# Gate broadcast as split float32r matmuls, and a new order for the layer-1 attention loop and its output-projection prefetch

A Trainium2 kernel in Tile, reviewed for correctness before it was run.

## The reference

~~~python
import math
import jax, jax.numpy as jnp
from jax import lax
import numpy as np
D_MODEL = 1024
BATCH = 1
SEQ = 1024
DEPTH = 2
N_MIXERS = 2
Q_BLOCK = 128
EPS = 1e-6
POS_OFFSET_MAX = 4096
MLA_HEADS = 16
MLA_NOPE = 64
MLA_ROPE = 32
MLA_V = 64
MLA_Q_RANK = 384
MLA_KV_RANK = 256
ROPE_BASE = 10000.0
MLA_GATE = MLA_HEADS * MLA_V
MLA_IN = MLA_Q_RANK + MLA_KV_RANK + MLA_ROPE + MLA_GATE
DIFF_HD = 64
DIFF_HEADS = D_MODEL // (2 * DIFF_HD)
DIFF_W = DIFF_HEADS * 2 * DIFF_HD
DIFF_IN = 4 * DIFF_W
N_MLA = (DEPTH + 1) // 2
N_DIFF = DEPTH // 2
kernel_name = "hybrid_mla_diffattn_adaln_encoder"
def rmsnorm(x, g):
    xf = x.astype(jnp.float32)
    y = xf * lax.rsqrt(jnp.mean(xf * xf, axis=-1, keepdims=True) + EPS)
    return (y * g.astype(jnp.float32)).astype(x.dtype)
def blockwise(fn, *arrs):
    b, s = arrs[0].shape[:2]
    nb = s // Q_BLOCK
    blocks = tuple(a.reshape((b, nb, Q_BLOCK) + a.shape[2:]).swapaxes(0, 1) for a in arrs)
    out = lax.map(fn, blocks)
    return out.swapaxes(0, 1).reshape((b, s) + out.shape[3:])
def rope_tables(positions):
    inv = ROPE_BASE ** (-jnp.arange(0, MLA_ROPE, 2, dtype=jnp.float32) / MLA_ROPE)
    ang = positions.astype(jnp.float32)[..., None] * inv
    return jnp.cos(ang), jnp.sin(ang)
def apply_rope(x, cos, sin):
    half = x.shape[-1] // 2
    x1, x2 = x[..., :half], x[..., half:]
    cos = cos.astype(x.dtype)
    sin = sin.astype(x.dtype)
    return jnp.concatenate([x1 * cos - x2 * sin, x1 * sin + x2 * cos], axis=-1)
def mla_mixer(h, positions, w_in, q_norm_g, w_q_up, kv_norm_g, w_kv_up, w_o):
    b, s, _ = h.shape
    proj = h @ w_in
    o1 = MLA_Q_RANK
    o2 = o1 + MLA_KV_RANK
    o3 = o2 + MLA_ROPE
    q_lat, kv_lat, k_rope, gate = proj[..., :o1], proj[..., o1:o2], proj[..., o2:o3], proj[..., o3:]
    q = (rmsnorm(q_lat, q_norm_g) @ w_q_up).reshape(b, s, MLA_HEADS, MLA_NOPE + MLA_ROPE)
    kv = (rmsnorm(kv_lat, kv_norm_g) @ w_kv_up).reshape(b, s, MLA_HEADS, MLA_NOPE + MLA_V)
    k_nope, v = kv[..., :MLA_NOPE], kv[..., MLA_NOPE:]
    cos, sin = rope_tables(positions)
    scale = (MLA_NOPE + MLA_ROPE) ** -0.5
    q_nope = q[..., :MLA_NOPE] * scale
    q_rope = apply_rope(q[..., MLA_NOPE:], cos[:, :, None], sin[:, :, None]) * scale
    k_rope = apply_rope(k_rope, cos, sin)
    def block(args):
        qn, qr = args
        sc = (jnp.einsum('bqhd,bkhd->bhqk', qn, k_nope)
              + jnp.einsum('bqhd,bkd->bhqk', qr, k_rope))
        p = jax.nn.softmax(sc.astype(jnp.float32), axis=-1)
        return jnp.einsum('bhqk,bkhd->bqhd', p.astype(v.dtype), v)
    o = blockwise(block, q_nope, q_rope)
    return (o.reshape(b, s, MLA_GATE) * jax.nn.silu(gate)) @ w_o
def diff_mixer(h, positions, w_in, lq1, lk1, lq2, lk2, head_g, w_o, lambda_init):
    b, s, _ = h.shape
    proj = h @ w_in
    q, k, v, gate = (proj[..., i * DIFF_W:(i + 1) * DIFF_W] for i in range(4))
    q = q.reshape(b, s, DIFF_HEADS, 2, DIFF_HD) * (DIFF_HD ** -0.5)
    k = k.reshape(b, s, DIFF_HEADS, 2, DIFF_HD)
    v = v.reshape(b, s, DIFF_HEADS, 2 * DIFF_HD)
    lam = (jnp.exp(jnp.sum(lq1.astype(jnp.float32) * lk1.astype(jnp.float32)))
           - jnp.exp(jnp.sum(lq2.astype(jnp.float32) * lk2.astype(jnp.float32)))
           + lambda_init)
    slopes = jnp.exp2(-8.0 * jnp.arange(1, DIFF_HEADS + 1, dtype=jnp.float32) / DIFF_HEADS)
    def block(args):
        qb, pb = args
        sc = jnp.einsum('bqhcd,bkhcd->bhcqk', qb, k).astype(jnp.float32)
        dist = jnp.abs(pb[:, :, None] - positions[:, None, :]).astype(jnp.float32)
        bias = -slopes[None, :, None, None, None] * dist[:, None, None]
        p = jax.nn.softmax(sc + bias, axis=-1)
        a = p[:, :, 0] - lam * p[:, :, 1]
        return jnp.einsum('bhqk,bkhd->bqhd', a.astype(v.dtype), v)
    o = blockwise(block, q, positions)
    o = rmsnorm(o, head_g) * (1.0 - lambda_init)
    return (o.reshape(b, s, DIFF_W) * jax.nn.silu(gate)) @ w_o
def setup_inputs(seed: int = 0) -> dict:
    key = jax.random.key(seed)
    ks = jax.random.split(key, 24)
    f32 = jnp.float32
    D = D_MODEL
    def nrm(k, shape, fan_in):
        return jax.random.normal(k, shape, f32) * (fan_in ** -0.5)
    def gain(k, shape):
        return 1.0 + 0.02 * jax.random.normal(k, shape, f32)
    x = jax.random.normal(ks[0], (BATCH, SEQ, D), f32)
    c = jax.random.normal(ks[1], (BATCH, D), f32)
    offs = jax.random.randint(ks[2], (BATCH, 1), 0, POS_OFFSET_MAX, dtype=jnp.int32)
    positions = (offs + jnp.arange(SEQ, dtype=jnp.int32)[None, :]).astype(jnp.int32)
    return {
        "x": x,
        "c": c,
        "positions": positions,
        "ada_w": nrm(ks[3], (DEPTH, D, 3 * D), D),
        "ada_b": 0.02 * jax.random.normal(ks[4], (DEPTH, 3 * D), f32),
        "norm_g": gain(ks[5], (DEPTH, D)),
        "mla_w_in": nrm(ks[6], (N_MLA, D, MLA_IN), D),
        "mla_q_norm_g": gain(ks[7], (N_MLA, MLA_Q_RANK)),
        "mla_w_q_up": nrm(ks[8], (N_MLA, MLA_Q_RANK, MLA_HEADS * (MLA_NOPE + MLA_ROPE)), MLA_Q_RANK),
        "mla_kv_norm_g": gain(ks[9], (N_MLA, MLA_KV_RANK)),
        "mla_w_kv_up": nrm(ks[10], (N_MLA, MLA_KV_RANK, MLA_HEADS * (MLA_NOPE + MLA_V)), MLA_KV_RANK),
        "mla_w_o": nrm(ks[11], (N_MLA, MLA_GATE, D), MLA_GATE),
        "diff_w_in": nrm(ks[12], (N_DIFF, D, DIFF_IN), D),
        "diff_lq1": 0.1 * jax.random.normal(ks[13], (N_DIFF, DIFF_HD), f32),
        "diff_lk1": 0.1 * jax.random.normal(ks[14], (N_DIFF, DIFF_HD), f32),
        "diff_lq2": 0.1 * jax.random.normal(ks[15], (N_DIFF, DIFF_HD), f32),
        "diff_lk2": 0.1 * jax.random.normal(ks[16], (N_DIFF, DIFF_HD), f32),
        "diff_head_g": gain(ks[17], (N_DIFF, 2 * DIFF_HD)),
        "diff_w_o": nrm(ks[18], (N_DIFF, DIFF_W, D), DIFF_W),
        "final_g": gain(ks[19], (D,)),
    }
def reference(x, c, positions, ada_w, ada_b, norm_g,
              mla_w_in, mla_q_norm_g, mla_w_q_up, mla_kv_norm_g, mla_w_kv_up, mla_w_o,
              diff_w_in, diff_lq1, diff_lk1, diff_lq2, diff_lk2, diff_head_g, diff_w_o,
              final_g):
    c_act = jax.nn.silu(c)
    for i in range(DEPTH):
        mod = c_act @ ada_w[i] + ada_b[i]
        shift, scale, gate = mod[:, :D_MODEL], mod[:, D_MODEL:2 * D_MODEL], mod[:, 2 * D_MODEL:]
        h = rmsnorm(x, norm_g[i]) * (1.0 + scale[:, None, :]) + shift[:, None, :]
        j = i // N_MIXERS
        if i % N_MIXERS == 0:
            y = mla_mixer(h, positions, mla_w_in[j], mla_q_norm_g[j], mla_w_q_up[j],
                          mla_kv_norm_g[j], mla_w_kv_up[j], mla_w_o[j])
        else:
            lambda_init = 0.8 - 0.6 * math.exp(-0.3 * i)
            y = diff_mixer(h, positions, diff_w_in[j], diff_lq1[j], diff_lk1[j],
                           diff_lq2[j], diff_lk2[j], diff_head_g[j], diff_w_o[j], lambda_init)
        x = x + gate[:, None, :] * y
    return rmsnorm(x, final_g)
_drawn_inputs = setup_inputs
def setup_inputs(seed=0):
    import zlib
    import numpy as np
    out = dict(_drawn_inputs(seed))
    spreads = {}
    factors = {'ada_b': 2.768,
     'norm_g': 5.533,
     'mla_q_norm_g': 8.0,
     'mla_kv_norm_g': 8.0,
     'diff_lq1': 3.784,
     'diff_lk1': 5.814,
     'diff_lq2': 3.726,
     'diff_lk2': 5.218,
     'diff_head_g': 8.0,
     'final_g': 2.822}
    for name, (base, spread) in spreads.items():
        noise = np.random.default_rng([zlib.crc32(name.encode()), seed]).standard_normal(out[name].shape)
        drawn = base * np.exp(spread * noise) if base else spread * noise
        out[name] = __import__('jax').numpy.asarray(drawn.astype(out[name].dtype))
    for name, factor in factors.items():
        out[name] = (out[name] * factor).astype(out[name].dtype)
    return out
~~~

## The kernel before

This version passed the check below.

Parts that the change does not touch are left out, as marked.

~~~python
import math
from contextlib import ExitStack
import concourse.bass as bass
import concourse.tile as tile
from concourse import mybir
from concourse.masks import make_identity
F32 = mybir.dt.float32
F32R = mybir.dt.float32r
I32 = mybir.dt.int32
AF = mybir.ActivationFunctionType
ALU = mybir.AluOpType
AX = mybir.AxisListType
PSUM = bass.MemoryType.PSUM
DRAM = bass.MemoryType.DRAM
P = 128
D = 1024
NT = D // P
EPS = 1e-6
NPAGES = 49
AHEAD = 2
QR, KVR, ROPE = 384, 256, 32
LAT = QR + KVR + ROPE
# ... lines 23 to 26 left out
LINIT = 0.8 - 0.6 * math.exp(-0.3)
INV_FREQ = [
# ... lines 29 to 36 left out
ROUND = 1.5 * 2.0 ** 23
# ... lines 38 to 46 left out
def body(tc, x, c, positions, ada_w, ada_b, norm_g, mla_w_in, mla_q_norm_g, mla_w_q_up,
# ... lines 48 to 51 left out
    with ctx:
        const = ctx.enter_context(tc.tile_pool(name="const", bufs=1))
        pgp = ctx.enter_context(tc.tile_pool(name="pages", bufs=NPAGES))
        col = ctx.enter_context(tc.tile_pool(name="col", bufs=1))
        psp = ctx.enter_context(tc.tile_pool(name="ps", bufs=2, space=PSUM))
        drp = ctx.enter_context(tc.tile_pool(name="dr", bufs=1, space=DRAM))
# ... lines 58 to 62 left out
        def page(shape=(P, D), dt=F32, name="pg"):
            return pgp.tile(list(shape), dt, tag="pg", name=nm(name))
        def S_():
            return psp.tile([P, 2, 512], F32, tag="S", name=nm("S"))
        def T_():
            return psp.tile([P, 512], F32, tag="T", name=nm("T"))
        def A_():
            return psp.tile([P, 512], F32, tag="A", name=nm("A"))
        def cl(n, tag, bufs=2, dt=F32):
            return col.tile([P, n], dt, tag=tag, bufs=bufs, name=nm(tag))
        def cst(shape, name, dt=F32):
            return const.tile(list(shape), dt, name=name)
        V, A, G, T = nc.vector, nc.scalar, nc.gpsimd, nc.tensor
        f = lambda ap: ap.bitcast(F32)
        def hi(eng, o, i):
            if eng == "A":
                A.activation(o, i, AF.Copy)
            elif eng == "V":
                V.tensor_copy(o, i)
            else:
                G.tensor_scalar(o, i, 1.0, 1.0, op0=ALU.mult, op1=ALU.mult)
        def lo(eng, o, i, h):
            (V if eng == "V" else G).tensor_tensor(o, i, f(h), op=ALU.subtract)
        def rsqrt_steps(v, y, t):
# ... lines 87 to 97 left out
        def rsqrt(v, n):
            y, t = cl(n, f"rsy{n}"), cl(n, f"rst{n}")
            for _ in rsqrt_steps(v, y, t):
                pass
            return y
        def mm3(ps, pairs, lh, ll, rh, rl):
            n = len(pairs)
            for i, k in enumerate(pairs):
                T.matmul(ps, lh(k), rh(k), start=i == 0, stop=False)
                T.matmul(ps, lh(k), rl(k), start=False, stop=False)
                T.matmul(ps, ll(k), rh(k), start=False, stop=i == n - 1)
        class Rows:
            def __init__(self, name):
                self.name = name
                self.t = {}
            def alloc(self, hf, js=range(4)):
                for j in js:
                    for z in range(2):
                        self.t[z, hf, j] = page((P, 2, 512), F32R, self.name)
            def half(self, z, k, hf):
                return self.t[z, hf, k // 2][:, k % 2, :]
            def tile(self, z, k, st):
                return self.half(z, k, st // 4)[:, (st % 4) * P:(st % 4 + 1) * P]
        ident = cst([P, P], "ident")
        make_identity(nc, ident)
        ones = cst([P, P], "ones")
        junk = cst([P, D], "junk", mybir.dt.bfloat16)
        G.memset(ones, 1.0)
        MAN = {mybir.EngineType.Activation, mybir.EngineType.DVE, mybir.EngineType.Pool}
        sc = page((P, 8, P), name="scratch")
        crow, ce, rows, pfl = sc[0:8, 0], sc[0:8, 1], sc[0:72, 2], sc[0:8, 3:6]
        pi = page((P, 3, P), I32, "scratch")
        prow, pint = pi[0:8, 0], pi[0:8, 1:3]
        cT, colsT, posT = cst([P, 8], "cT"), cst([P, 72], "colsT"), cst([P, 24], "posT")
        gq, gkv, hg = colsT[:, 64:67], colsT[:, 67:69], colsT[:, 69:70]
        ng = [colsT[:, 8 * i:8 * i + 8] for i in range(2)]
        ab = [colsT[:, 16 + 24 * i:16 + 24 * i + 16] for i in range(2)]
        def small_loads():
            R = lambda ap: ap.rearrange("(k p) -> k p", p=P)
            for o, i in ((crow, R(c[0])), (rows[0:16, :], R(norm_g.rearrange("a b -> (a b)"))),
                         (rows[16:64, :], R(ada_b.rearrange("a b -> (a b)"))), (rows[64:67, :], R(mla_q_norm_g[0])),
                         (rows[67:69, :], R(mla_kv_norm_g[0])), (rows[69:70, :], diff_head_g[0:1, :]),
                         (prow, R(positions[0]))):
                nc.sync.dma_start(o, i)
                yield 1
        def c_columns():
            A.activation(ce, crow, AF.Tanh, scale=0.5)
            V.tensor_scalar(ce, ce, 0.5, 0.5, op0=ALU.mult, op1=ALU.add)
            V.tensor_tensor(ce, ce, crow, op=ALU.mult)
            tp = T_()
            T.transpose(tp[:, 0:8], ce, ident[0:8, 0:8])
            V.tensor_copy(cT, tp[:, 0:8])
# ... lines 150 to 154 left out
        def small_columns():
            tp = T_()
            T.transpose(tp[:, 0:70], rows[0:70, :], ident[0:70, 0:70])
            A.activation(colsT[:, 0:70], tp[:, 0:70], AF.Copy)
            A.activation(hg, hg, AF.Copy, scale=1.0 - LINIT)
            tp = T_()
            for j in range(3):
                T.transpose(tp[:, j * 8:j * 8 + 8], pfl[:, j, :], ident[0:8, 0:8])
            A.activation(posT, tp[:, 0:24], AF.Copy)
        def norm_rows(src, e):
            ss = cl(4, "ss")
# ... lines 166 to 168 left out
        def norm_scale(src, ss, e):
# ... lines 170 to 172 left out
            for j in range(4):
                (V if e[j % len(e)] == "V" else G).tensor_scalar(src[j], src[j], r[:, j:j + 1], 1.0, op0=ALU.mult, op1=ALU.mult)
        def transpose4(xn, kt, ps=T_):
            tp = ps()
            for j in range(4):
                T.transpose(tp[:, j * P:(j + 1) * P], xn[j][:, kt * P:(kt + 1) * P], ident)
            return tp
        def ada_acc(layer, part):
# ... lines 181 to 185 left out
            for k in range(8 + AHEAD):
# ... lines 187 to 189 left out
                if k == 0:
                    acc = page(name="acc")
                    V.tensor_scalar(acc, ws[0], cT[:, 0:1], None, op0=ALU.mult)
                elif k > 0:
                    V.scalar_tensor_tensor(acc, ws[k], cT[:, k:k + 1], acc, op0=ALU.mult, op1=ALU.add)
                yield acc if k >= 0 else 1
        def ada_red(acc, red, part):
            for j in range(2):
                tp = T_()
                for i in range(4):
                    T.transpose(tp[:, i * P:(i + 1) * P], acc[:, (4 * j + i) * P:(4 * j + i + 1) * P], ident)
                V.tensor_reduce(red[:, part, 4 * j:4 * j + 4], tp.rearrange("p (a b) -> p a b", b=P),
                                axis=AX.X, op=ALU.add)
        def ada_cols(layer, accs):
            for part in range(2):
                for acc in ada_acc(layer, part):
                    yield
                accs.append(acc)
        def ada_cols_end(layer, accs, res):
            red = cst([P, 2, 8], f"ada{layer}")
            for part in range(2):
                ada_red(accs[part], red, part)
                yield
            b, a = red[:, 0, :], red[:, 1, :]
            V.tensor_tensor(red.rearrange("p a b -> p (a b)"), red.rearrange("p a b -> p (a b)"), ab[layer], op=ALU.add)
            V.scalar_tensor_tensor(a, a, 1.0, ng[layer], op0=ALU.add, op1=ALU.mult)
            res += [a, b]
        def ada_gate(layer):
            for acc in ada_acc(layer, 2):
                yield
            g = page(name="gate")
            nc.sync.dma_start(g[0:1, :], ada_b[layer:layer + 1, 2 * D:3 * D])
            yield
            V.tensor_tensor(acc[0:1, :], acc[0:1, :], g[0:1, :], op=ALU.add)
            yield
            for j in range(2):
                tp = A_()
                T.matmul(tp, ones, acc[:, j * 512:(j + 1) * 512], start=True, stop=True)
                A.activation(g[:, j * 512:(j + 1) * 512], tp, AF.Copy)
            yield
            nc.sync.dma_start(GD[layer], g)
        def row_load(src):
            t = page(name="row")
            nc.sync.dma_start(t, src)
            return t
        def wload(w, c0, n):
            kn = D // n
            raws = []
            for kk in range(8 // kn):
                raw = page((P, kn, n), name="wraw")
                nc.sync.dma_start(raw, w[kk * kn * P:(kk + 1) * kn * P, c0:c0 + n].rearrange("(j p) n -> p j n", p=P))
                raws.append(raw)
            return raws, kn
        def wsplit(raws, kn):
            tiles = []
            for raw in raws:
                shape = (P, kn, D // kn)
                h_, l_ = page(shape, F32R, "wh"), page(shape, F32R, "wl")
                hi("V", h_, raw)
                lo("P", l_, raw, h_)
                tiles.append((h_, l_))
            return (lambda k, s: tiles[k // kn][0][:, k % kn, s]), (lambda k, s: tiles[k // kn][1][:, k % kn, s])
# ... lines 252 to 256 left out
        def wo_load(w, k):
            raw = page(name="woraw")
            nc.sync.dma_start(raw, w[k * P:(k + 1) * P, :])
            return raw
        def wo_split(raw, e, e2="P"):
            h_, l_ = page(dt=F32R, name="woh"), page(dt=F32R, name="wol")
            hi(e, h_, raw)
            lo(e2, l_, raw, h_)
            return h_, l_
        def o_split(oT, og, hf, k):
            src = og[k][:, hf * 512:(hf + 1) * 512]
            hi("A", oT.half(0, k, hf), src)
            lo("V", oT.half(1, k, hf), src, oT.half(0, k, hf))
        def out_k(ps, st, oT, wo, k, ns=(0, 1)):
            for n in ns:
                cn = slice(n * 512, (n + 1) * 512)
                o = ps[n] if isinstance(ps, tuple) else ps[:, n]
                T.matmul(o, oT.tile(0, k, st), wo[k][0][:, cn], start=k == 0, stop=False)
                T.matmul(o, oT.tile(0, k, st), wo[k][1][:, cn], start=False, stop=False)
                T.matmul(o, oT.tile(1, k, st), wo[k][0][:, cn], start=False, stop=k == 7)
        def out_mm(ps, st, oT, wo, ks, side=iter(())):
            for n in range(2):
                for k in ks:
                    out_k(ps, st, oT, wo, k, (n,))
                    if k % 2:
                        next(side, 0)
        def project_out(st, oT, wo, gate, res, o, ps=None, side=iter(())):
            if ps is None:
                ps = S_()
                out_mm(ps, st, oT, wo, range(8), side)
            if isinstance(ps, tuple):
                for n in range(2):
                    sl = slice(n * 512, (n + 1) * 512)
                    V.tensor_tensor(o[:, sl], ps[n], gate[:, sl], op=ALU.mult)
            else:
# ... lines 292 to 297 left out
        NL = LAT // 2
        ab1, GD = [], drp.tile([2, P, D], F32, name="GD")
# ... lines 300 to 309 left out
        def lat_mm(ps, st, ks):
            for n in range(2):
                for k in ks:
                    o = half(ps, n)
                    T.matmul(o, hT.tile(0, k, st), wlat(k, n, 0), start=k == 0, stop=False)
                    T.matmul(o, hT.tile(0, k, st), wlat(k, n, 1), start=False, stop=False)
                    T.matmul(o, hT.tile(1, k, st), wlat(k, n, 0), start=False, stop=k == 7)
        def lat_part(ps, st, ks, lo_):
            for n in range(2):
                for k in ks:
                    o = half(ps, n)
                    if lo_:
                        T.matmul(o, hT.tile(1, k, st), wlat(k, n, 0), start=False, stop=k == 7)
                    else:
                        T.matmul(o, hT.tile(0, k, st), wlat(k, n, 0), start=k == 0, stop=False)
                        T.matmul(o, hT.tile(0, k, st), wlat(k, n, 1), start=False, stop=False)
# ... lines 326 to 531 left out
        OGD = drp.tile([8, P, D], F32, name="OGD")
# ... lines 533 to 564 left out
        RD = drp.tile([2, H0, ROPE, D], F32R, name="RD")
# ... lines 566 to 614 left out
        def v_split(raw):
# ... lines 616 to 620 left out
            return w
        def v_rows(qd, s2, psum=A_):
            w = Vw[qd]
            if s2 == 0:
# ... lines 625 to 650 left out
        def qk_split(raw, kraw):
# ... lines 652 to 657 left out
            return (lambda z, k: qw[:, z, k].rearrange("p a b -> p (a b)")), (lambda z, k: kw[:, z, k].rearrange("p a b -> p (a b)"))
        def q_half(pr, qw, hf, psum=A_):
            ps = psum()
            mm3(ps, range(3), lambda k: qw(0, k), lambda k: qw(1, k),
# ... lines 662 to 669 left out
            for i in range(2):
                q, src = Qt[2 * pr + i, hf], ps[i * 64:(i + 1) * 64, :]
                V.scalar_tensor_tensor(q[0:64, 1], src, SC0, f(q[0:64, 0]), op0=ALU.mult, op1=ALU.subtract)
        def k_half(pr, kw, hf, psum=A_):
            sl = slice(hf * 512, (hf + 1) * 512)
            ps = psum()
# ... lines 676 to 695 left out
        class Unit0:
            def __init__(self, u):
                self.h, self.qt = divmod(u, 8)
            def scores(self):
                q = Qt[self.h, self.qt // 4]
                b = self.h % 3
                sl = slice((self.qt % 4) * P, (self.qt % 4 + 1) * P)
                self.ps = S_()
                for n in range(2):
# ... lines 705 to 707 left out
                    T.matmul(self.ps[:, n], q[:, 1, sl], Kh[b][:, kn], start=False, stop=True)
            def maximum(self):
                self.m = cl(1, "m", 4)
                V.tensor_reduce(self.m, self.ps, axis=AX.XY, op=ALU.max, negate=True)
# ... lines 712 to 766 left out
        DD = drp.tile([8, P, D], F32, name="DD")
# ... lines 768 to 857 left out
        NU = 8 * H0
# ... lines 859 to 882 left out
        with tc.manual_schedule(engines=MAN):
            for u in range(-2, NU + 2):
# ... lines 885 to 890 left out
                if u in (NU - 2, NU - 1):
                    for k in (range(4) if u < NU - 1 else range(4, 7)):
                        out_k(part[0], 0, oT, wo, k)
                done = u % 2 == 0 and u >= 2
                if done:
                    ch = u // 2 - 1
                    ps = pv0(ch // 4, chunks[ch])
                if u == NU:
                    out_mm(part[1], 1, oT, wo, range(7))
                if 0 <= u < NU:
                    tps = chunks[u // 2].transposes(units[u])
                if u + 2 < NU:
                    units[u + 2].maximum()
                if 0 <= u < NU:
                    chunks[u // 2].split(units[u], tps)
# ... lines 906 to 910 left out
        X1 = drp.tile([D, D], F32, name="X1")
        OD = drp.tile([H1, P, D], F32, name="OD")
        hT = Rows("hT")
        def res_tile(src, st):
            t = page(name="res")
            nc.sync.dma_start(t, src[st * P:(st + 1) * P, :])
            return t
        def out_rows0(st, res, side=iter(())):
            o = page(name="x1")
            if st < 2:
                out_mm(part[st], st, oT, wo, (7,))
            project_out(st, oT, wo, once["gate"], res, o, part[st] if st < 2 else None, side)
            nc.sync.dma_start(X1[st * P:(st + 1) * P, :], o)
            return o
        def h1_half(xn, hf):
            hT.alloc(hf)
            for kt in range(8):
                tp = transpose4(xn, kt, A_ if kt & 2 else T_)
                t = page((P, 512), name="ht")
                if kt % 2 == 1:
                    V.tensor_scalar(t, tp, A1[:, kt:kt + 1], B1[:, kt:kt + 1], op0=ALU.mult, op1=ALU.add)
                    hi("A", hT.half(0, kt, hf), t)
                else:
                    A.activation(t, tp, AF.Identity, scale=A1[:, kt:kt + 1], bias=B1[:, kt:kt + 1])
                    hi("V", hT.half(0, kt, hf), t)
                lo("V" if kt % 2 else "P", hT.half(1, kt, hf), t, hT.half(0, kt, hf))
                yield 1
        class Head:
# ... lines 939 to 942 left out
        COLS = {"Q": 0, "K": D, "V": 2 * D, "G": 3 * D}
        def block_load(kind, h):
            raw = page((P, 8, P), name="wblk")
            c0 = COLS[kind] + h * P
            nc.sync.dma_start(raw, diff_w_in[0, :, c0:c0 + P].rearrange("(j p) n -> p j n", p=P))
            return raw
        def block_split(raw):
            h_, l_ = page((P, 8, P), F32R, "wbh"), page((P, 8, P), F32R, "wbl")
            hi("V", h_, raw)
            lo("P", l_, raw, h_)
            return h_, l_
        def pair_load(h):
            raws = []
            for kk in range(2):
                raw = page((P, 4, 256), name="wblk")
                nc.sync.dma_start(raw, diff_w_in[0, kk * 512:(kk + 1) * 512, 2 * D + h * P:2 * D + (h + 2) * P]
                                  .rearrange("(j p) n -> p j n", p=P))
                raws.append(raw)
            return raws
        def pair_split(raws):
            res = []
            for raw in raws:
                h_, l_ = page((P, 4, 256), F32R, "wbh"), page((P, 4, 256), F32R, "wbl")
                hi("V", h_, raw)
                lo("P", l_, raw, h_)
                res.append((h_, l_))
            return res
        def pair_mm(ps, w, s2):
            for j in range(2):
                st, o = 2 * s2 + j, ps[:, j * 256:(j + 1) * 256]
                for k in range(8):
                    wh, wl = (t[:, k % 4, :] for t in w[k // 4])
                    T.matmul(o, hT.tile(0, k, st), wh, start=k == 0, stop=False)
                    T.matmul(o, hT.tile(0, k, st), wl, start=False, stop=False)
                    T.matmul(o, hT.tile(1, k, st), wh, start=False, stop=k == 7)
        def block_mm(ps, w, hf, ks, side=iter(())):
            for k in ks:
                a, b = hT.half(0, k, hf), hT.half(1, k, hf)
                T.matmul(ps, w[0][:, k], a, start=k == 0, stop=False)
                T.matmul(ps, w[0][:, k], b, start=False, stop=False)
                T.matmul(ps, w[1][:, k], a, start=False, stop=k == 7)
                next(side, 0)
        def k_done(hd, hf, ps):
            if hf == 0:
                hd.kk = [page(dt=F32R, name="KK") for _ in range(2)]
            sl = slice(hf * 512, (hf + 1) * 512)
            hi("A", hd.kk[0][:, sl], ps)
            yield
            V.tensor_tensor(hd.kk[1][:, sl], ps, f(hd.kk[0][:, sl]), op=ALU.subtract)
        def q_done(hd, hf, ps):
            t = hd.qq[hf] = page((P, 2, 512), F32R, "QQ")
            sc = 0.125 * 2.0 ** (hd.h + 1)
            A.activation(t[:, 0], ps, AF.Copy, scale=sc)
            yield
            V.scalar_tensor_tensor(t[:, 1], ps, sc, f(t[:, 0]), op0=ALU.mult, op1=ALU.subtract)
        def v_done(hd, hf, ps):
            hd.vt = page((P, 512), name="vt")
            A.activation(hd.vt, ps, AF.Copy)
            yield
        def v_turn(hd, hf):
            tp = T_()
            for i in range(4):
                T.transpose(tp[:, i * P:(i + 1) * P], hd.vt[:, i * P:(i + 1) * P], ident)
            if hf == 0:
                hd.v = [page((P, 8, P), F32R, "V1") for _ in range(2)]
            src = tp.rearrange("p (a b) -> p a b", b=P)
            o = slice(4 * hf, 4 * hf + 4)
            hi("A", hd.v[0][:, o], src)
            V.tensor_tensor(hd.v[1][:, o], src, f(hd.v[0][:, o]), op=ALU.subtract)
        def w_done(hd, s2, ps):
            two = (hd, heads[hd.h + 1])
            if s2 == 0:
                for d in two:
                    d.v = [page((P, 8, P), F32R, "V1") for _ in range(2)]
            src, o = ps.rearrange("p (a b c) -> p b a c", a=2, b=2), slice(2 * s2, 2 * s2 + 2)
            for i, d in enumerate(two):
                hi("A", d.v[0][:, o], src[:, i])
            yield
            for i, d in enumerate(two):
# ... lines 1022 to 1030 left out
        DONE = {"Q": q_done, "K": k_done, "V": v_done, "W": w_done, "G": g_done}
# ... lines 1032 to 1035 left out
        for st in range(4):
# ... lines 1037 to 1039 left out
            for k in (2 * st, 2 * st + 1):
                o_split(oT, og, 1, k)
        nlam = cst([P, 1], "nlam")
        tp = T_()
        T.matmul(tp[:, 0:1], ones[0:1, :], once["lam"], start=True, stop=True)
        V.tensor_copy(nlam, tp[:, 0:1])
        xn = x1
        norm_rows(xn, "VP")
        x1 = []
        FIRST = ["K", "Q"]
# ... lines 1050 to 1082 left out
        class Unit1:
            def __init__(self, u):
                self.u = u
                self.h, self.qt = divmod(u, 8)
                self.ps, self.p, self.m = [None] * 2, [None] * 2, [None] * 2
            def scores(self):
                hd = heads[self.h]
                q, k = hd.qq[self.qt // 4], hd.kk
# ... lines 1091 to 1093 left out
                for i, (zq, zk) in enumerate(terms):
                    for n in range(2):
                        for c_ in range(2):
                            r = slice(c_ * 64, (c_ + 1) * 64)
                            T.matmul(self.ps[c_][:, n], q[r, zq, sl], k[zk][r, n * 512:(n + 1) * 512],
                                     start=i == 0, stop=i == 2)
            def maximum(self, c_):
                m = self.m[c_] = cl(1, "m1", 6)
                p = self.p[c_] = page(name="p")
                V.tensor_tensor_reduce(out=p, in0=self.ps[c_].rearrange("p a b -> p (a b)"), in1=dist[self.u],
                                       op0=ALU.subtract, op1=ALU.max, scale=1.0, scalar=-3.0e38, accum_out=m)
                V.tensor_scalar(m, m, -(2.0 ** -(self.h + 1)), None, op0=ALU.mult)
            def exp(self, c_):
                p = self.p[c_]
                if c_ == 1:
                    self.l1 = cl(1, "l1", 4)
                A.activation(p, p, AF.Exp, bias=self.m[c_], scale=2.0 ** -(self.h + 1),
                             accum_out=L0[self.h][:, self.qt:self.qt + 1] if c_ == 0 else self.l1)
            def ratio(self):
                V.reciprocal(self.l1, self.l1)
                V.scalar_tensor_tensor(self.l1, L0[self.h][:, self.qt:self.qt + 1], nlam, self.l1, op0=ALU.mult, op1=ALU.mult)
            def combine(self):
                p0, p1 = self.p
                V.scalar_tensor_tensor(p0, p1, self.l1, p0, op0=ALU.mult, op1=ALU.add)
                self.p = p0
        def pv1(acc, h, ch):
            v = heads[h].v
            ps = acc[:, 0:256]
            for j, (z, t) in enumerate(((0, ch.h), (1, ch.h), (0, ch.l))):
                for k in range(8):
                    T.matmul(ps, v[z][:, k, :], t[k // 4][:, k % 4, :], start=j + k == 0, stop=j == 2 and k == 7)
        def out1(h, qc, t):
            tp = T_()
            for j in range(2):
                T.transpose(tp[:, j * P:(j + 1) * P], t[:, j * P:(j + 1) * P], ident)
            A.activation(O1[h][:, 2 * qc:2 * qc + 2, :], tp[:, 0:256].rearrange("p (a b) -> p a b", b=P), AF.Copy)
            for j in range(2):
                qt = 2 * qc + j
                A.activation(junk[:, 0:P], tp[:, j * P:(j + 1) * P], AF.Square, accum_out=SS[h][:, qt:qt + 1])
        def finish1(h):
# ... lines 1134 to 1142 left out
            for qt in range(8):
                V.tensor_scalar(o[:, qt], o[:, qt], y[:, qt:qt + 1], None, op0=ALU.mult)
                if qt % 2:
                    yield 1
        def finish1b(h):
            o, g = O1[h], heads[h].g
            for n in range(2):
                tp = T_()
                for i in range(4):
                    T.transpose(tp[:, i * P:(i + 1) * P], o[:, 4 * n + i], ident)
                sl = slice(n * 512, (n + 1) * 512)
                V.tensor_tensor(g[:, sl], tp, g[:, sl], op=ALU.mult)
            if h < 6:
# ... lines 1156 to 1158 left out
        og, O1, SS, L0, dist = {}, {}, {}, {}, {}
        wo, wor, oT, part = [], [], Rows("oT"), []
        NU = 8 * H1
        units = [Unit1(u) for u in range(NU)]
        chunks = [Chunk() for _ in range(NU // 2)]
        blocks = [(b[0], int(b[1])) for b in (
            "V0 K1 Q1 W1 K2 Q2 G0 K3 Q3 W3 K4 Q4 G1 K5 Q5 W5 K6 Q6 G2 K7 Q7 V7 G3 G4 G5 G6 G7").split()]
        NB = len(blocks)
        stream = [(b, i) for b in range(NB) for i in range(4 if blocks[b][0] == "W" else 2)][1:]
        NS = len(stream) - 1
        stream = {s: stream[s + 1] for s in range(-1, NS)}
        def dist_load(u):
            if u < NU:
                dist[u] = page(name="dist")
                nc.sync.dma_start(dist[u], DD[u % 8])
        wq = wb[1]
        wb = {0: wv, 1: block_split(raws[1])}
        for u in range(2):
            dist_load(u)
        DOUBLE = (4, 11, 16, 23, 28, 35, 40, 47, 52)
        starts, nu = {}, 0
        for s in range(-1, NS):
            n = min(2 if s in DOUBLE else 1, NU - nu)
            starts[s] = [units[v] for v in range(nu, nu + n)]
            nu += n
        last = max(s for s in starts if starts[s])
        FIN = {s + 1: blocks[b][1] for s, (b, i) in stream.items() if blocks[b][0] == "G" and i == 1 and s + 1 < NS}
        WLOAD = {54: (0, 1), 55: (2, 3), 56: (4, 5), 57: (6, 7)}
        WSPLIT = {55: (0, 1), 56: (2, 3), 57: (4, 5)}
        WFILL = {56: (0, 1), 57: (2, 3)}
        OALLOC = {54: (0,), 55: (1,), 56: (2,)}
        with tc.manual_schedule(engines=MAN):
            fin = iter(())
            pend, turn, outs = iter(()), None, None
            gate1 = ada_gate(1)
            for s in range(-1, NS):
                nxs, curs = starts[s], starts.get(s - 1, [])
                for nx in nxs:
                    dist_load(nx.u + 2)
                b, hf = stream[s]
                kind, h = blocks[b]
                n = 4 if kind == "W" else 2
                if hf == n - 1 and b + 2 < NB:
                    k2, h2 = blocks[b + 2]
                    raws[b + 2] = pair_load(h2) if k2 == "W" else block_load(k2, h2)
                for nx in nxs:
                    if nx.qt == 0:
                        O1[nx.h], SS[nx.h], L0[nx.h] = page((P, 8, P), name="o"), cl(8, "oss", 3), cl(8, "l0", 3)
                if s < 0:
                    ps = A_()
                    block_mm(ps, wq, 1, range(4))
                for nx in nxs[:1]:
                    nx.scores()
                if s < 0:
                    block_mm(ps, wq, 1, range(4, 8))
                next(pend, 0)
                if outs:
                    t = cl(256, "ot")
                    A.activation(t, outs[2][:, 0:256], AF.Copy)
                for nx in nxs[:1]:
                    nx.maximum(0)
                    nx.exp(0)
                for c in curs[:1]:
                    tps = chunks[c.u // 2].transposes(c)
                for nx in nxs[:1]:
                    nx.maximum(1)
                    nx.exp(1)
                    if s < 0:
                        pend = q_done(heads[0], 1, ps)
                        next(pend)
                    next(pend, 0)
                    nx.ratio()
                    nx.combine()
                for c in curs[:1]:
                    chunks[c.u // 2].split(c, tps)
                next(pend, 0)
                for k in WFILL.get(s, ()):
                    if not part:
                        part += [S_(), S_()]
                    for st in range(2):
                        out_k(part[st], st, oT, wo, k)
                ps = A_()
                if kind == "W":
                    pair_mm(ps, wb[b], hf)
                else:
                    block_mm(ps, wb[b], hf, range(8))
                for nx in nxs[1:]:
                    nx.scores()
                    for c_ in range(2):
                        nx.maximum(c_)
                        nx.exp(c_)
                    nx.ratio()
                    nx.combine()
                if turn:
                    v_turn(*turn)
                    turn = None
                if outs:
                    out1(outs[0], outs[1], t)
                    outs = None
                pump(fin, 4 if s <= last + 2 else 99)
                if any(c.u >= 8 and c.u % 2 == 0 for c in curs):
                    pump(gate1)
                if s in FIN:
                    finish1b(FIN[s])
                pend = DONE[kind](heads[h], hf, ps)
                if kind == "V":
                    turn = heads[h], hf
                if hf == n - 2 and b + 1 < NB:
                    wb[b + 1] = (pair_split if blocks[b + 1][0] == "W" else block_split)(raws[b + 1])
                for i, c in enumerate(curs):
                    if i:
                        chunks[c.u // 2].split(c, chunks[c.u // 2].transposes(c))
                    if c.u % 2:
                        acc = A_()
                        pv1(acc, c.h, chunks[c.u // 2])
                        outs = c.h, (c.u // 2) % 4, acc
                    if c.u >= 8 and c.u % 8 == 0:
                        fin = finish1(c.u // 8 - 1)
                if s == last + 2:
                    fin = finish1(H1 - 1)
                for k in WLOAD.get(s, ()):
                    wor.append(wo_load(diff_w_o[0], k))
                    if k < 6:
                        og[k] = page(name="og")
                        nc.sync.dma_start(og[k], OD[k])
                oT.alloc(0, OALLOC.get(s, ()))
                for k in WSPLIT.get(s, ()):
                    wo.append(wo_split(wor[k], "A", "V" if k in () else "P"))
                    o_split(oT, og, 0, k)
            for _ in pend:
                pass
        kd, ks = len(sum(WFILL.values(), ())), len(wo)
        for k in range(len(wor), 8):
            wor.append(wo_load(diff_w_o[0], k))
            if k < 6:
                og[k] = page(name="og")
                nc.sync.dma_start(og[k], OD[k])
        oT.alloc(0, [j for j in range(4) if (0, 0, j) not in oT.t])
        fg = page(name="fg")
        nc.sync.dma_start(fg, final_g.unsqueeze(0).to_broadcast([P, D]))
        if not part:
            part += [S_(), S_()]
        part.append((A_(), A_()))
        for k in range(8):
            if k == 3:
                finish1b(7)
            if k >= ks:
                wo.append(wo_split(wor[k], "A", "V" if k % 2 else "P"))
                o_split(oT, og, 0, k)
            for st in range(3):
                if st == 2 or k >= kd:
                    out_k(part[st], st, oT, wo, k)
        oT.alloc(1)
        for k in range(8):
            o_split(oT, og, 1, k)
        gate = row_load(GD[1])
        def rows_norm(st, o):
            ss = cl(1, "fss")
            A.activation(junk, o, AF.Square, accum_out=ss)
            V.tensor_scalar(ss, ss, 1.0 / D, EPS, op0=ALU.mult, op1=ALU.add)
            r = rsqrt(ss, 1)
            V.scalar_tensor_tensor(o, o, r, fg, op0=ALU.mult, op1=ALU.mult)
            nc.sync.dma_start(out[0, st * P:(st + 1) * P, :], o)
        res, last = res_tile(X1, 0), None
        for st in range(7):
            rn = res_tile(X1, st + 1)
            o = page(name="x2")
            project_out(st, oT, wo, gate, res, o, part[st] if st < 3 else None)
            res = rn
            if last:
                rows_norm(*last)
            last = st, o
        ps, ss, o = (A_(), A_()), cl(2, "fs2"), page(name="x2")
        for n in range(2):
            sl = slice(n * 512, (n + 1) * 512)
            for k in range(8):
                out_k(ps, 7, oT, wo, k, (n,))
            if n == 0:
                rows_norm(*last)
# ... lines 1338 to 1343 left out
        r = rsqrt(ss[:, 0:1], 1)
        A.activation(o[:, 0:512], o[:, 0:512], AF.Copy, scale=r)
        V.tensor_scalar(o[:, 512:D], o[:, 512:D], r, None, op0=ALU.mult)
        for n in range(2):
            sl = slice(n * 512, (n + 1) * 512)
            nc.sync.dma_start(out[0, 7 * P:8 * P, sl], o[:, sl])
INS=['x','c','positions','ada_w','ada_b','norm_g','mla_w_in','mla_q_norm_g','mla_w_q_up','mla_kv_norm_g','mla_w_kv_up','mla_w_o','diff_w_in','diff_lq1','diff_lk1','diff_lq2','diff_lk2','diff_head_g','diff_w_o','final_g']
def kernel(**inputs):
# ... lines 1352 to 1355 left out
    from concourse.bass_utils import run_bass_kernel_spmd
    nc = bacc.Bacc("TRN2", target_bir_lowering=False, num_devices=1)
    arrays, args = {}, []
    for name in INS:
        a = np.ascontiguousarray(inputs[name])
        arrays[f"in_{name}_dram"] = a
        args.append(nc.dram_tensor(f"in_{name}_dram", a.shape, mybir.dt.from_np(a.dtype), kind="ExternalInput").ap())
    args.append(nc.dram_tensor("out_0_dram", (1,1024,1024), mybir.dt.float32, kind="ExternalOutput").ap())
    with tile.TileContext(nc, schedule_with_timeline_sim=True) as tc:
        body(tc, *args)
    r = run_bass_kernel_spmd(nc, [arrays], core_ids=[0])
    return r.results[0]["out_0_dram"]
~~~

## The change

The change replaces the fp32 ones-matmul that broadcasts the adaLN gate row with two float32r matmuls on a high and a low part. In the layer-1 loop it places the second unit's scores between the two halves of the block projection and moves its exponentials later. Head finishing (`finish1b`) goes into a queue that drains only in steps without an `out1`. The output-projection weights and head outputs are loaded one or two steps earlier, and some of them are split one step earlier.

~~~diff
--- before.py
+++ after.py
@@ -122,8 +122,10 @@
         make_identity(nc, ident)
         ones = cst([P, P], "ones")
         junk = cst([P, D], "junk", mybir.dt.bfloat16)
         G.memset(ones, 1.0)
+        onesr = cst([P, P], "onesr", F32R)
+        A.activation(onesr, ones, AF.Copy)
         MAN = {mybir.EngineType.Activation, mybir.EngineType.DVE, mybir.EngineType.Pool}
         sc = page((P, 8, P), name="scratch")
         crow, ce, rows, pfl = sc[0:8, 0], sc[0:8, 1], sc[0:72, 2], sc[0:8, 3:6]
         pi = page((P, 3, P), I32, "scratch")
@@ -220,13 +222,18 @@
             g = page(name="gate")
             nc.sync.dma_start(g[0:1, :], ada_b[layer:layer + 1, 2 * D:3 * D])
             yield
             V.tensor_tensor(acc[0:1, :], acc[0:1, :], g[0:1, :], op=ALU.add)
+            ah, al = page(dt=F32R, name="gh"), page(dt=F32R, name="gl")
+            hi("A", ah, acc)
+            yield
+            lo("V", al, acc, ah)
             yield
             for j in range(2):
-                tp = A_()
-                T.matmul(tp, ones, acc[:, j * 512:(j + 1) * 512], start=True, stop=True)
-                A.activation(g[:, j * 512:(j + 1) * 512], tp, AF.Copy)
+                tp, sl = (A_, T_)[j](), slice(j * 512, (j + 1) * 512)
+                T.matmul(tp, onesr, ah[:, sl], start=True, stop=False)
+                T.matmul(tp, onesr, al[:, sl], start=False, stop=True)
+                A.activation(g[:, sl], tp, AF.Copy)
             yield
             nc.sync.dma_start(GD[layer], g)
         def row_load(src):
             t = page(name="row")
@@ -966,10 +973,10 @@
                 hi("V", h_, raw)
                 lo("P", l_, raw, h_)
                 res.append((h_, l_))
             return res
-        def pair_mm(ps, w, s2):
-            for j in range(2):
+        def pair_mm(ps, w, s2, js):
+            for j in js:
                 st, o = 2 * s2 + j, ps[:, j * 256:(j + 1) * 256]
                 for k in range(8):
                     wh, wl = (t[:, k % 4, :] for t in w[k // 4])
                     T.matmul(o, hT.tile(0, k, st), wh, start=k == 0, stop=False)
@@ -1182,14 +1189,14 @@
             starts[s] = [units[v] for v in range(nu, nu + n)]
             nu += n
         last = max(s for s in starts if starts[s])
         FIN = {s + 1: blocks[b][1] for s, (b, i) in stream.items() if blocks[b][0] == "G" and i == 1 and s + 1 < NS}
-        WLOAD = {54: (0, 1), 55: (2, 3), 56: (4, 5), 57: (6, 7)}
-        WSPLIT = {55: (0, 1), 56: (2, 3), 57: (4, 5)}
+        WLOAD = {52: (0,), 53: (1,), 54: (2, 3), 55: (4, 5), 56: (6, 7)}
+        WSPLIT = {54: (0,), 55: (1, 2), 56: (3, 4), 57: (5,)}
         WFILL = {56: (0, 1), 57: (2, 3)}
-        OALLOC = {54: (0,), 55: (1,), 56: (2,)}
+        OALLOC = {53: (0,), 54: (1,), 55: (2,)}
         with tc.manual_schedule(engines=MAN):
-            fin = iter(())
+            fin, ready = iter(()), []
             pend, turn, outs = iter(()), None, None
             gate1 = ada_gate(1)
             for s in range(-1, NS):
                 nxs, curs = starts[s], starts.get(s - 1, [])
@@ -1237,31 +1244,41 @@
                         part += [S_(), S_()]
                     for st in range(2):
                         out_k(part[st], st, oT, wo, k)
                 ps = A_()
-                if kind == "W":
-                    pair_mm(ps, wb[b], hf)
-                else:
-                    block_mm(ps, wb[b], hf, range(8))
-                for nx in nxs[1:]:
-                    nx.scores()
-                    for c_ in range(2):
-                        nx.maximum(c_)
-                        nx.exp(c_)
-                    nx.ratio()
-                    nx.combine()
+                for i in range(2):
+                    if kind == "W":
+                        pair_mm(ps, wb[b], hf, (i,))
+                    else:
+                        block_mm(ps, wb[b], hf, range(4 * i, 4 * i + 4))
+                    if i == 0:
+                        for nx in nxs[1:]:
+                            nx.scores()
+                            nx.maximum(0)
+                            nx.maximum(1)
+                done1 = outs
                 if turn:
                     v_turn(*turn)
                     turn = None
                 if outs:
                     out1(outs[0], outs[1], t)
                     outs = None
+                for nx in nxs[1:]:
+                    nx.exp(0)
+                    nx.exp(1)
+                    nx.ratio()
+                    nx.combine()
                 pump(fin, 4 if s <= last + 2 else 99)
                 if any(c.u >= 8 and c.u % 2 == 0 for c in curs):
                     pump(gate1)
                 if s in FIN:
-                    finish1b(FIN[s])
+                    ready.append(FIN[s])
+                if ready and not done1:
+                    finish1b(ready.pop(0))
                 pend = DONE[kind](heads[h], hf, ps)
+                if s == NS - 1:
+                    for _ in pend:
+                        pass
                 if kind == "V":
                     turn = heads[h], hf
                 if hf == n - 2 and b + 1 < NB:
                     wb[b + 1] = (pair_split if blocks[b + 1][0] == "W" else block_split)(raws[b + 1])
@@ -1282,12 +1299,10 @@
                         og[k] = page(name="og")
                         nc.sync.dma_start(og[k], OD[k])
                 oT.alloc(0, OALLOC.get(s, ()))
                 for k in WSPLIT.get(s, ()):
-                    wo.append(wo_split(wor[k], "A", "V" if k in () else "P"))
+                    wo.append(wo_split(wor[k], "A", "V"))
                     o_split(oT, og, 0, k)
-            for _ in pend:
-                pass
         kd, ks = len(sum(WFILL.values(), ())), len(wo)
         for k in range(len(wor), 8):
             wor.append(wo_load(diff_w_o[0], k))
             if k < 6:
@@ -1300,11 +1315,12 @@
             part += [S_(), S_()]
         part.append((A_(), A_()))
         for k in range(8):
             if k == 3:
-                finish1b(7)
+                for h in ready + [7]:
+                    finish1b(h)
             if k >= ks:
-                wo.append(wo_split(wor[k], "A", "V" if k % 2 else "P"))
+                wo.append(wo_split(wor[k], "A", "V"))
                 o_split(oT, og, 0, k)
             for st in range(3):
                 if st == 2 or k >= kd:
                     out_k(part[st], st, oT, wo, k)
~~~

## The check

The check is the build for the chip, then a run in the instruction-level simulator with its race detector on. The run must end, and the outputs must be finite and agree with the reference within bounds. The ways it can end:

A. it passes
B. a data race: two accesses to the same memory (SBUF, PSUM or DRAM) that nothing orders, a PSUM bank conflict among them
C. a semaphore race: a wait that different increments can meet, or an increment or clear that is not ordered with a wait and can change what the wait sees
D. deadlock or hang: instructions wait on each other for ever, whether the build finds the cycle, the simulator stops, or the run times out
E. NaN or inf turns up in an output or on the way
F. wrong values: finite, but they differ from the reference by more than the check allows
G. a read of memory that was never written or still holds another tile's data, or an access out of bounds
H. the build refuses the kernel: no space, an operand or instruction that the hardware rules do not allow, or a check of the builder such as low-precision accumulation
I. the chip stops the program with an error

## The review, before the run

**Order of OD writes and reads (highest risk).** `finish1b(h)` for h < 6 must write `OD[h]`; its tail is left out, but the `k < 6` loads `nc.sync.dma_start(og[k], OD[k])` have no other source. The change moves both ends, so the steps need numbers.

- The block string has 27 blocks, three of them W, so NS = 58 and s runs from -1 to 57. G3 to G7 take steps 48 to 57 in pairs. FIN is {14:0, 28:1, 42:2, 50:3, 52:4, 54:5, 56:6}.
- With nine DOUBLE steps, s=51 starts unit 60, s=52 starts 61 and 62, and s=53 starts 63. Hence `last` = 53.
- `outs` is set at the end of a step whose `curs` holds an odd unit. `done1 = outs` is therefore true at s when `starts[s-2]` holds an odd unit.

| head | queued | blocked by | finished | OD load |
|---|---|---|---|---|
| 2 | 42 | 47 and 49 (s=42, 43) | 44 | 54 |
| 3 | 50 | 57 | 51 | 54 |
| 4 | 52 | 59 | 53 | 55 |
| 5 | 54 | 61 (s=54), 63 (s=55) | 56 | **55** |
| 6 | 56 | queue behind 5 | 57 | none |

Head 5 is wrong. `WLOAD` has `55: (4, 5)`, so `og[5]` is loaded from `OD[5]` at the end of step 55. `ready.append(FIN[s])` queued head 5 at 54, and `if ready and not done1` refuses it at 54 and again at 55. `finish1b(5)` is traced at step 56. The old code finished head 5 at 54 and loaded it at 56.

Tile derives dependencies from traced order. The load gets no producer, and the later store only waits behind it as a write after a read. This is ordered, so it is not a race, but it is the wrong order. `OD` has its own DRAM tile, and slice 5 has never been written at that point. The simulator holds NaN there. `WSPLIT` 57 runs `o_split(oT, og, 0, 5)`, so the NaN enters `oT` and contraction block k=5 of every output row. Nothing reloads `og[5]`.

**Gate broadcast.** `acc` is fully written by `V.tensor_scalar(acc, ws[0], ...)`, so `hi("A", ah, acc)` reads no uninitialised lanes. `onesr` is written before use and 1.0 is exact. One tile starts with `start=True` and ends with `stop=True`, and both operands are float32r. Numerics are safe.

**Gate generator trips.** It now takes about 15 pumps instead of 14. Even units 8 to 62 offer up to 28, so GD[1] is stored in time. The layer-0 pump is in omitted lines and could not be counted.

**PSUM.** S uses 4 banks, T 2 and A 2, which is all eight. At the gate pump the T tiles of `transposes` have been consumed by `split`, and A holds only `ps`. The second unit's scores reuse S after the first unit's `maximum` reads. `pair_mm` still finishes j=0 before j=1 starts in the same bank, so one group's start does not damage an open group.

**Page slots.** My count of live pages peaks at about 44 of 49 in steps 52 to 57: 16 for `hT`, 6 for head 7, up to four O1, the chunk, p, weights, `og`, `wo` and `oT`. The two extra gate pages replace `ada_w` pages already consumed. No slot deadlock is seen.

**SBUF space.** 49 pages take 196 KiB. The Trainium skill's SBUF page leaves about 208 KiB after the descriptor scratch. `onesr` adds 512 bytes per partition to a remainder whose other users are partly hidden; a small doubt remains.

**Other safe points.** `pend` is drained at s = NS-1, before the last splits. `ready` is empty after step 57, so `ready + [7]` finishes head 7 only. `finish1(7)` is set at step 55 and pumped with 99 from step 56.

**Least trusted place:** the `OD[5]` load in `WLOAD[55]` against the deferred `finish1b(5)`. It should surface as NaN, though a tool might report it as an unwritten read.

A 4%, B 2%, C 1%, D 4%, E 53%, F 4%, G 27%, H 4%, I 1%.

Forecast: E

## The result

The version produced NaN or inf.

~~~text
NonfiniteError: OD_8470 has 131072 nan elements, 100%
~~~

## The repair

A later version passed the same check. Against the failing version:

~~~diff
--- before.py
+++ after.py
@@ -1266,19 +1266,19 @@
                     nx.exp(0)
                     nx.exp(1)
                     nx.ratio()
                     nx.combine()
                 pump(fin, 4 if s <= last + 2 else 99)
                 if any(c.u >= 8 and c.u % 2 == 0 for c in curs):
                     pump(gate1)
                 if s in FIN:
                     ready.append(FIN[s])
-                if ready and not done1:
+                if ready and (s > last or not done1):
                     finish1b(ready.pop(0))
                 pend = DONE[kind](heads[h], hf, ps)
                 if s == NS - 1:
                     for _ in pend:
                         pass
                 if kind == "V":
                     turn = heads[h], hf
                 if hf == n - 2 and b + 1 < NB:
                     wb[b + 1] = (pair_split if blocks[b + 1][0] == "W" else block_split)(raws[b + 1])
~~~

## Why

**The fault.** The change moved both ends of one store-and-load pair, and for head 5 they crossed. The two places are the queue test

`if ready and not done1:`
`    finish1b(ready.pop(0))`

and the load table entry `55: (4, 5)` in `WLOAD`, whose loop runs `nc.sync.dma_start(og[k], OD[k])` for k < 6. The body of `finish1b`'s `if h < 6:` branch is left out. No other line shown fills `OD`, and the loads need a source.

**The steps.** There are 27 blocks. Three are W blocks with four steps and the rest have two, which gives 60 entries. One is dropped, so s runs from -1 to 57 and NS is 58. Block G5 takes steps 52 and 53, so `FIN` holds head 5 at step 54.

With the nine `DOUBLE` steps, step 52 starts units 61 and 62 and step 53 starts unit 63. `last` is therefore 53. `outs` is set at the end of step s when `starts[s-1]` holds an odd unit, so `done1` is true in step s when `starts[s-2]` holds one.

- Step 54: head 5 is queued. `starts[52]` holds unit 61, so `done1` is true and head 5 waits.
- Step 55: `starts[53]` holds unit 63, so `done1` is true again. At the end of the step `WLOAD[55]` loads `OD[5]`.
- Step 56: `starts[54]` is empty, so `finish1b(5)` runs, one step after the load.

Tile takes dependencies from the order in which the code is written. The load found no earlier writer to wait for, so it read DRAM that was never written, which the simulator fills with NaN. The message fits: 131072 is 128 × 1024, exactly one slice of `OD`, and 100% of it is NaN. The message does not name the slice. Counting steps does: heads 0 to 4 are finished at steps 15, 29, 44, 51 and 53, each before its load at step 52 to 55. Only head 5 is late.

Before the change, head 5 was finished at step 54 and loaded at step 56. The crossing needs both edits. With the load left at step 56 the deferred finish would still come first, because `finish1b` stands above the `WLOAD` loop in the step (not run).

**The repair.** Its only change is `if ready and (s > last or not done1):`. With `last` at 53, the test no longer looks at `done1` from step 54 on. `finish1b(5)` runs at step 54, ahead of the load at step 55. Head 6 moves from step 57 to step 56. Up to step 53 the condition is the same as in the failing version.

This cures the fault: the load now has a real writer and a real dependency. It does not hide a bad value from the check. The gate broadcast, `onesr`, the reordered second unit, `pair_mm` and the new split tables are the same in the version that passed, so none of them fails the check by itself.

**What remains open.** The exact lines by which `finish1b` fills `OD` are left out. The message does not say at which instruction the simulator stopped. It names `OD` itself, which suits the load as the first reader.

## On a chip

Yes, by the code: `og[5]` would receive whatever the DRAM buffer held, nothing reloads it, and head 5's part of the contraction for every output row would be built from those bytes and not from head 5's output. Nothing shown says what those bytes would be on a chip, so the result might be finite and raise no error.

## The review in hindsight

The review found the fault and chose the right letter. The deciding step was the table that set each head's finishing step against its load step. Expanding `starts` and `done1` for steps 54 and 55 showed head 5 refused twice: "`finish1b(5)` is traced at step 56" against a load "at the end of step 55". It also separated this from a race, since the later store is ordered behind the load, and it noted that nothing reloads `og[5]`.

One detail went further than the run shows. The review followed the NaN into `oT` and every output row, while the tool named `OD` itself, one slice of 131072 elements. The consequence drawn is sound, but the check objected at the source. The 27% on G covered the nearby reading that an unwritten read would be reported as such.

## What to carry to other kernels

When a change both defers a producer and brings forward its consumer through a scratch buffer, write out the trip number of each for every item, the last ones above all. Tile orders conflicting accesses as the code writes them, so a load written before its store does not wait for that store and reads stale or unwritten memory without any race. A queue that drains only when a condition is false needs its worst-case delay worked out against the first consumer; here two busy steps in a row were enough.
